# A change to a kernel

A Trainium2 kernel in raw Bass. Each change is traced through the code before it is run; then its result is given, and at the end why.

## The inputs

From the reference program:

~~~python
D_MODEL = 1024
BATCH = 1
SEQ = 1024
DEPTH = 1
MEM_LEN = 256
EPS = 1e-6
NEG = -1e30
MAX_POS_OFFSET = 4096
MLA_HEADS = 4
MLA_NOPE = 64
MLA_ROPE = 32
MLA_V = 64
MLA_Q_RANK = 192
MLA_KV_RANK = 128
MLA_OUT = MLA_HEADS * MLA_V
ROPE_THETA = 10000.0
LRU_WIDTH = 512
LRU_BLOCKS = 8
LRU_BLOCK = LRU_WIDTH // LRU_BLOCKS
CONV_W = 4
LRU_C = 8.0
DIFF_HEADS = 4
DIFF_DK = 32
DIFF_DV = 2 * DIFF_DK
DIFF_QK = DIFF_HEADS * 2 * DIFF_DK
DIFF_OUT = DIFF_HEADS * DIFF_DV
MIX_WIDTH = MLA_OUT + LRU_WIDTH + DIFF_OUT
IN_SPLITS = (
    MLA_Q_RANK,
    MLA_Q_RANK + MLA_KV_RANK,
    MLA_Q_RANK + MLA_KV_RANK + MLA_ROPE,
    MLA_Q_RANK + MLA_KV_RANK + MLA_ROPE + LRU_WIDTH,
    MLA_Q_RANK + MLA_KV_RANK + MLA_ROPE + 2 * LRU_WIDTH,
    MLA_Q_RANK + MLA_KV_RANK + MLA_ROPE + 2 * LRU_WIDTH + DIFF_QK,
    MLA_Q_RANK + MLA_KV_RANK + MLA_ROPE + 2 * LRU_WIDTH + 2 * DIFF_QK,
)
N_BUCKETS = 32
MAX_DIST = 128
CROSS_HEADS = 4
CROSS_DH = D_MODEL // CROSS_HEADS
~~~

The reference program's inputs, by name, type and shape:

~~~text
x: float32 [1, 1024, 1024]
mem: float32 [1, 256, 1024]
positions: int32 [1, 1024]
rel_bias: float32 [32, 4]
norm_mix: float32 [1, 1024]
w_in: float32 [1, 1024, 2144]
mla_q_norm: float32 [1, 192]
mla_w_uq: float32 [1, 192, 384]
mla_kv_norm: float32 [1, 128]
mla_w_ukv: float32 [1, 128, 512]
lru_conv_w: float32 [1, 4, 512]
lru_conv_b: float32 [1, 512]
lru_w_a: float32 [1, 8, 64, 64]
lru_b_a: float32 [1, 8, 64]
lru_w_x: float32 [1, 8, 64, 64]
lru_b_x: float32 [1, 8, 64]
lru_lambda: float32 [1, 512]
diff_lambda: float32 [1, 4, 32]
diff_norm: float32 [1, 64]
out_norm_mla: float32 [1, 256]
out_norm_lru: float32 [1, 512]
w_out: float32 [1, 1024, 1024]
norm_cross: float32 [1, 1024]
norm_mem: float32 [1, 1024]
w_cq: float32 [1, 1024, 1024]
w_ckv: float32 [1, 1024, 2048]
w_co: float32 [1, 1024, 1024]
norm_ffn: float32 [1, 1024]
peer_w_q: float32 [1, 1024, 1024]
peer_keys: float32 [1, 2, 128, 64]
peer_u: float32 [1, 16384, 1024]
peer_v: float32 [1, 16384, 1024]
norm_final: float32 [1024]
~~~

## The kernel

This version passes the check below. Parts that the changes do not touch are left out, as marked.

~~~python
import math
from contextlib import ExitStack
import concourse.bass as bass
import numpy as np
from concourse import mybir
F32 = mybir.dt.float32
I32 = mybir.dt.int32
U32 = mybir.dt.uint32
ALU = mybir.AluOpType
ACT = mybir.ActivationFunctionType
AX_X = mybir.AxisListType.X
P = 128
D = 1024
KT = D // P
SEQ = 1024
NB = SEQ // P
MEM = 256
MT = MEM // P
EPS = 1e-6
NEG = -1e30
MLA_H, NOPE, ROPE, MLA_V = 4, 64, 32, 64
Q_RANK, KV_RANK = 192, 128
MLA_SCALE = 1.0 / math.sqrt(NOPE + ROPE)
ROPE_THETA = 10000.0
LRU_W, LRU_G, CONV_W = 512, 64, 4
LT = LRU_W // P
DIFF_H, DK, DV = 4, 32, 64
DIFF_SCALE = 1.0 / math.sqrt(DK)
LAM_INIT = 0.8 - 0.6 * math.exp(-0.3 * 0)
CROSS_H = 4
CROSS_SCALE = 1.0 / math.sqrt(D // CROSS_H)
BUCKETS, MAX_DIST = 32, 128
HEADS, NKEYS, TOPK = 8, 128, 16
EXPERTS = HEADS * TOPK
HALF = 512
# ... lines 36 to 42 stand in the diff
BLOCK_SLICES = 2 * (IN_TILES + 4 * KT)
W_SHIFT = (-MEM_SLICES) % W_RING
BAND = 2 * SEQ - P
_COLS = [("mix", KT), ("cross", KT), ("mem", KT), ("ffn", KT), ("qn", 2), ("kvn", 1), ("yn", KT), ("conv_w", CONV_W * LT),
         ("conv_b", LT), ("gate_b", 2 * LT), ("lam", LT), ("freq", 1), ("sign", 1)]
COL, N_COLS = {}, 0
for _name, _n in _COLS:
    COL[_name] = N_COLS
    N_COLS += _n
def bucket_starts():
    exact = BUCKETS // 2
    out = [float(j) for j in range(1, exact + 1)]
    for j in range(1, BUCKETS - exact):
        out.append(float(math.ceil(exact * (MAX_DIST / exact) ** (j / (BUCKETS - exact)))))
    return out
TWO_PI_A = 6.28125
TWO_PI_B = float(np.float32(np.round((2 * math.pi - TWO_PI_A) * 2 ** 21) / 2 ** 21))
TWO_PI_C = 2 * math.pi - TWO_PI_A - TWO_PI_B
ROUND = 1.5 * 2.0 ** 23
PIECES = [("norm_mix", 1.5), ("project_0", 3.9), ("project_1", 5.9), ("project_2", 4.2), ("latents", 0.9),
          ("project_3", 4.2), ("project_4", 2.4), ("mla_up", 1.5), ("conv", 0.8), ("gates", 2.8), ("recur", 2.1),
          ("mla_0", 3.8), ("mla_1", 3.4), ("mla_2", 2.6), ("mla_3", 2.4), ("diff_0", 3.9), ("diff_1", 4.4),
          ("diff_2", 4.5), ("diff_3", 4.4), ("join", 1.4), ("mix_out", 8.9), ("norm_cross", 1.5), ("cross_q", 8.5),
          ("cross_scores", 0.8), ("cross_mix", 1.5), ("cross_out", 8.9), ("norm_ffn", 1.5), ("peer_q", 8.5),
          ("peer_scores", 1.5), ("top_0", 3.9), ("choose_0", 7.5), ("top_1", 5.0), ("choose_1", 9.0)]
FRONT_END = EXPERTS
def on_vector(j):
    return j % SHARE == SHARE - 1
def sum_index(j):
    return j - j // SHARE
def spans():
    total, done, out = sum(n for _, n in PIECES), 0, []
    for name, n in PIECES:
        out.append((name, FRONT_END * done / total, FRONT_END * (done + n) / total))
# ... lines 77 to 86 stand in the diff
FIRST = EXPERTS // 2
# ... lines 88 to 94 stand in the diff
        def pb(name, cols):
            return ctx.enter_context(nc.psum_tensor(name, [P, cols], F32))
        def sem(name):
# ... lines 98 to 103 stand in the diff
        cols = sb("cols", [P, N_COLS])
        ffn_row = sb("ffn_row", [P, D])
        wuq = sb("wuq", [P, 2, MLA_H * P])
        wukv = sb("wukv", [P, 2, MLA_H * NOPE])
        wgate = sb("wgate", [P, 2, LT, P])
        keys = sb("keys", [P, 2 * NKEYS])
        mem_k = sb("mem_k", [P, KT, MEM])
        mem_v = sb("mem_v", [P, MT, D])
        k_mla = sb("k_mla", [NOPE + ROPE, MLA_H, SEQ])
        v_mla = sb("v_mla", [P, NB, MLA_H * MLA_V])
        k_diff = sb("k_diff", [P, 2, SEQ])
        v_diff = sb("v_diff", [P, NB, DIFF_H * DV])
        x_next = sb("x_next", [P, D])
        x_cur = sb("x_cur", [P, D])
        h_cur = sb("h_cur", [P, D])
        xs = sb("xs", [P, D])
        hT = sb("hT", [P, KT, P])
        e0 = sb("e0", [P, D])
        e1 = sb("e1", [P, D])
        pT = sb("pT", [P, KT, P])
        bias_t = sb("bias_t", [P, 2, SEQ])
        x_in = bias_t[:, 1, :]
        feat_a = sb("feat_a", [P, KT * P])
        feat_b = sb("feat_b", [P, KT * P])
        conv_in = sb("conv_in", [P, LT, P + CONV_W - 1])
        rope_t = sb("rope_t", [NOPE + ROPE, 2, P])
        k_swap = sb("k_swap", [NOPE + ROPE, P])
        h_last = sb("h_last", [P, LT])
        small = sb("small", [P, 128])
        gates_c = sb("gates_c", [P, 2 * LT])
        lru_c = sb("lru_c", [P, 2 * LT])
        lam_t = sb("lam_t", [P, 8])
        pos_i = sb("pos_i", [P, NB], I32)
        pos_q = sb("pos_q", [P, NB])
# ... lines 138 to 145 stand in the diff
        coef = acts
        diag = sb("diag", [P, 4, P])
        out_stat = sb("out_stat", [P, 8])
        latent = feat_a[:, 0:3 * P].rearrange("p (a t) -> p a t", a=3)
        latent_n = feat_a[:, 3 * P:6 * P].rearrange("p (a t) -> p a t", a=3)
        q_diff = feat_a[:, 6 * P:8 * P].rearrange("p (a t) -> p a t", a=2)
        q_mla = feat_b[:, 0:4 * P].rearrange("p (a t) -> p a t", a=4)
        gelu_g = feat_b[:, 4 * P:8 * P].rearrange("p (a t) -> p a t", a=4)
        feat_q = feat_a[:, :].rearrange("p (a t) -> p a t", a=KT)
        cross_oT = feat_b[:, :].rearrange("p (a t) -> p a t", a=KT)
        lru_x = e0[:, 0:512].rearrange("p (a t) -> p a t", a=LT)
        lru_a = e0[:, 512:1024].rearrange("p (a t) -> p a t", a=LT)
        lru_t = e1[:, 0:512].rearrange("p (a t) -> p a t", a=LT)
        lru_i = e1[:, 512:1024].rearrange("p (a t) -> p a t", a=LT)
        table = dots[:, 0:BUCKETS * DIFF_H]
        steps_t = acts[:, 0:(BUCKETS - 1) * DIFF_H]
        top_v = feat_b[:, 0:256].rearrange("p (a k) -> p a k", k=TOPK)
        top_i = feat_b[:, 256:512].bitcast(U32).rearrange("p (a k) -> p a k", k=TOPK)
        top_f = feat_b[:, 512:768].rearrange("p (a k) -> p a k", k=TOPK)
        best_v = feat_b[:, 768:896].rearrange("p (a k) -> p a k", k=TOPK)
        best_i = feat_b[:, 896:1024].bitcast(U32).rearrange("p (a k) -> p a k", k=TOPK)
        pick = pT[:, 0:4, :]
        pick_i = pT[:, 4:6, :].bitcast(U32)
        ids_next, g_next = pT[:, 6, :].bitcast(U32), pT[:, 7, :]
        mem_t = rows[:, 14:16, :].rearrange("p a (k m) -> p (a k) m", m=MEM)
        near = SEQ - 2 * P
        band = [rows[:, 2 * h:2 * h + 2, :].rearrange("p a c -> p (a c)") for h in range(DIFF_H + 1)]
        ahead = rows[:, 13, :]
        gap, dist, hidden = ahead[:, 0:256], ahead[:, 256:512], ahead[:, 512:768]
        ps_sum = pb("ps_sum", D)
        ps_p = [pb("ps_p0", 512), pb("ps_p1", 512)]
        ps_s = pb("ps_s", D)
# ... lines 178 to 180 left out
        cols_in, rows_in, pos_in, mem_in = sem("cols_in"), sem("rows_in"), sem("pos_in"), sem("mem_in")
        consts_in = sem("consts_in")
        w_landed = [sem(f"w_landed{i}") for i in range(W_RING)]
        w_used = sem("w_used")
        consts_made = sem("consts_made")
        ones_made = sem("ones_made")
        ahead_made = sem("ahead_made")
        dve_step, act_step, pool_step = sem("dve_step"), sem("act_step"), sem("pool_step")
        band_step, near_step, any_step, top_step = (sem(n) for n in ("band_step", "near_step", "any_step", "top_step"))
        pre = {n: sem("pre_" + n) for n in
               ("square", "xs", "turned", "memT", "k_out", "v_out", "abs", "exp", "lamsum",
                "lamexp", "rope_arg", "rope_done", "rope_stored", "band", "stored", "flag", "steps", "gaps", "near")}
        x_landed, rope_landed = sem("x_landed"), sem("rope_landed")
        bias_landed, bias_used = [sem("bias_landed0"), sem("bias_landed1")], sem("bias_used")
        handed = sem("handed")
        squared, scaled, turned, hT_made = sem("squared"), sem("scaled"), sem("turned"), sem("hT_made")
        proj_out = [sem(f"proj_out{g}") for g in range(5)]
        lat_sq, lat_sum, lat_n = sem("lat_sq"), sem("lat_sum"), sem("lat_n")
        up_q, up_k, up_v, q_swap, q_nope, q_rope, k_rope, kv_out = (sem(n) for n in (
            "up_q", "up_k", "up_v", "q_swap", "q_nope", "q_rope", "k_rope", "kv_out"))
        conv_done, gate_ps, gate_out, decay_out, root_in, root_out = (sem(n) for n in (
            "conv_done", "gate_ps", "gate_out", "decay_out", "root_in", "root_out"))
        lru_sq, lru_sum, lru_done = sem("lru_sq"), sem("lru_sum"), sem("lru_done")
        s_ps, s_max, s_exp, w_done = sem("s_ps"), sem("s_max"), sem("s_exp"), sem("w_done")
        p_turned, pT_made, pv_ps = sem("p_turned"), sem("pT_made"), sem("pv_ps")
        y_made, y_turned, yT_made = sem("y_made"), sem("y_turned"), sem("yT_made")
        out_added = sem("out_added")
        q_out = sem("q_out")
        c_ps, c_max, c_exp, c_norm, c_turned, c_pT, co_ps, co_out = (sem(n) for n in (
            "c_ps", "c_max", "c_exp", "c_norm", "c_turned", "c_pT", "co_ps", "co_out"))
# ... lines 211 to 219 stand in the diff
        fin_sum, fin_sq, fin_made, fin_stored = sem("fin_sum"), sem("fin_sq"), sem("fin_made"), sem("fin_stored")
        class Steps:
            def __init__(self, semaphore):
                self.sem, self.origin, self.n = semaphore, 0, 0
            def start(self, origin):
                self.origin, self.n = origin, 0
            def note(self, ins):
                ins.then_inc(self.sem, 1)
                self.n += 1
            def settle(self, eng):
                eng.wait_ge(self.sem, self.origin + self.n)
            def run(self, eng, ins):
                self.note(ins)
                self.settle(eng)
        def ge(eng, semaphore, value):
            if isinstance(value, int) and value <= 0:
                return
            eng.wait_ge(semaphore, value)
# ... lines 238 to 243 left out
        class Pace:
            def __init__(self, position):
                self.position, self.at, self.bp = position, 0, None
                self.first = self.last = 0
            def start(self, bp):
                self.at, self.bp = 0, bp
            def to(self, r):
                if self.bp is not None:
                    for p in range(self.at, r):
                        self.position(self.bp, p)
# ... lines 254 to 262 left out
        def counter(eng, name):
            reg = eng.alloc_register(name)
            eng.reg_mov(reg, 0)
            return reg
        wide = [NB]
        def key_tiles(b):
            return 2 if isinstance(b, int) else wide[0]
        def wait_more(eng, semaphore, waited, n):
            eng.wait_ge(semaphore, eng.snap(waited) + n)
            eng.reg_add(waited, waited, n)
        block = ctx.enter_context(nc.Block())
        @block.sync
        def _(sp):
            def load_w(i, n):
                slot = (i + W_SHIFT) % W_RING if isinstance(n, int) and n < MEM_SLICES else (i - MEM_SLICES) % W_RING
                ge(sp, w_used, n - W_RING + 1)
# ... lines 279 to 284 left out
            sp.dma_start(rows[:, 11, :].bitcast(I32), positions.partition_broadcast(P)).then_inc(pos_in, 16)
            sp.dma_start(pos_i[:, :], pos_cols).then_inc(pos_in, 16)
            sp.dma_start(table[:, :], rel_bias.partition_broadcast(P)).then_inc(rows_in, 16)
            sp.dma_start(g_cur[:, 0:4 * DK], diff_lambda.partition_broadcast(P)).then_inc(rows_in, 16)
# ... lines 289 to 303 left out
            def store_mask():
# ... lines 305 to 311 left out
                with sp.Else():
                    for reg, value in ((row_at, 0), (col_at, 0), (row_step, P), (col_step, 0)):
                        sp.reg_mov(reg, value)
                    with sp.Fori(0, NB) as b:
                        for h in range(DIFF_H + 1):
                            sp.wait_ge(ones_made, 1)
                            sp.wait_ge(pre["band"], b * (DIFF_H + 1) + (h + 1))
                            sp.dma_start(bias_d[h, bass.ds(b * P, P), 0:SEQ], rows[:, h, :]).then_inc(pre["stored"], 16)
                    sp.wait_ge(pre["stored"], 16 * NB * (DIFF_H + 1))
                sp.nop()
            def store_band(h, n):
                sp.dma_start(bias_d[h, 0:P, :], rows[:, 2 * h:2 * h + 2, :].rearrange("p a c -> p (a c)")[:, 0:BAND])\
                  .then_inc(pre["stored"], 16)
                sp.wait_ge(pre["stored"], 16 * n)
            def store_biases():
# ... lines 327 to 331 left out
                with sp.Else():
                    sp.nop()
                sp.nop()
# ... lines 335 to 337 left out
            def load_bias(b, h):
                turn = (h + 1) % (DIFF_H + 1)
                at, left = sp.snap(row_at, min_val=0, max_val=SEQ - P), sp.snap(col_at, min_val=0, max_val=SEQ - P)
# ... lines 341 to 343 left out
                else:
                    ge(sp, bias_used, b * (DIFF_H + 1) + max(turn - 1, 0))
                sp.dma_start(bias_t[:, turn % 2, :], bias_d[h, bass.ds(at, P), bass.ds(left, SEQ)]).then_inc(bias_landed[turn % 2], 16)
# ... lines 347 to 349 left out
            def load_x(b):
# ... lines 351 to 353 left out
                ge(sp, bias_used, b * (DIFF_H + 1) - 1)
                sp.dma_start(x_in[:, :], x[bass.ds(b * P, P), :]).then_inc(x_landed, 16)
            def load_rope(b):
                sp.wait_ge(ones_made, 1)
                ge(sp, q_rope, b)
                ge(sp, k_rope, b)
                sp.dma_start(rope_t[NOPE:NOPE + ROPE, :, :],
                             rope_d[:, :, bass.ds(b * P, P)].rearrange("c r t -> r c t")).then_inc(rope_landed, 16)
# ... lines 362 to 391 left out
            def load_gain(b):
                sp.wait_ge(ones_made, 1)
                sp.wait_ge(ids_handed, 2 * b + 2)
                sp.dma_start(e1[:, :], final_gain.partition_broadcast(P)).then_inc(gain_landed, 16)
            pace = Pace(None)
            pace.run(front, 0)
            with sp.Fori(1, NB) as b:
                pace.run(front, b)
                load_gain(b)
            sp.wait_ge(fin_stored, 16 * NB)
        @block.gpsimd
        def _(pool):
            pool.memset(ident[:, :], 0.0).then_inc(pool_step, 1)
            pool.iota(iota_i[:, :], [[1, TOPK]], base=0, channel_multiplier=0).then_inc(consts_made, 1)
            pool.iota(rows[:, 13, :].bitcast(I32), [[1, SEQ]], base=0, channel_multiplier=-1).then_inc(consts_made, 1)
            pool.wait_ge(pool_step, 1)
            pool.affine_select(out=ident[:, :], in_=ident[:, :], compare_op=ALU.not_equal, fill=1.0, base=0,
# ... lines 409 to 442 stand in the diff
                wait()
                for j, start in enumerate(bucket_starts()):
                    for m, h in zip(mask, heads):
                        add(pool.tensor_scalar(m, dist, start, steps_t[:, j * DIFF_H + h:j * DIFF_H + h + 1], ALU.is_ge, ALU.mult))
                    wait()
                    for m, d in zip(mask, dst):
                        add(pool.tensor_tensor(d, d, m, ALU.add))
                    wait()
            pool.wait_ge(consts_made, 3)
            pool.tensor_copy(ahead, ahead.bitcast(I32)).then_inc(ahead_made, 1)
            pool.wait_ge(ahead_made, 1)
            pool.wait_ge(pre["steps"], 1)
            pool.wait_ge(pre["flag"], 1)
            jumps = pool.alloc_register("jumps_pool")
            pool.reg_load(jumps, flag[0:1, 0:1])
            with pool.If_eq(jumps, 0):
                band_steps = Steps(band_step)
                mask = [rows[:, 10, h * 256:(h + 1) * 256] for h in range(DIFF_H)]
# ... lines 461 to 468 left out
                pool.nop().then_inc(pre["gaps"], 1)
# ... lines 470 to 478 left out
            with pool.Else():
                dist_any, hidden_any = rows[:, 5, :], rows[:, 11, :]
                mask = [rows[:, 6 + h, :] for h in range(DIFF_H)]
                tiles = [rows[:, h, :] for h in range(DIFF_H + 1)]
                first_ahead, own = lam_t[:, 6:7], lam_t[:, 7:8]
                any_waited, noted = counter(pool, "any_waited"), [0]
# ... lines 485 to 490 left out
                stored_waited = counter(pool, "stored_waited")
# ... lines 492 to 494 left out
                with pool.Fori(0, NB) as b:
                    add(pool.tensor_copy(own, pos_q[:, bass.ds(b, 1)]))
                    wait()
                    add(pool.tensor_scalar(dist_any, rows[:, 12, :], own, -1.0, ALU.subtract, ALU.mult))
                    wait()
                    add(pool.tensor_scalar(dist_any, dist_any, 0.0, None, ALU.max))
                    add(pool.memset(tiles[DIFF_H], 0.0))
                    wait()
                    bias_of(add, wait, dist_any, mask, tiles[0:DIFF_H], range(DIFF_H))
                    add(pool.tensor_scalar(hidden_any, ahead, first_ahead, NEG, ALU.is_gt, ALU.mult))
                    wait()
                    add(pool.tensor_scalar(first_ahead, first_ahead, float(P), None, ALU.add))
                    wait()
                    for h in range(DIFF_H + 1):
                        pool.tensor_tensor(tiles[h], tiles[h], hidden_any, ALU.add).then_inc(pre["band"], 1)
                    wait_more(pool, pre["stored"], stored_waited, 16 * (DIFF_H + 1))
# ... lines 511 to 524 stand in the diff
        def _(pe):
            def mem_slice(i):
                slot = (i + W_SHIFT) % W_RING
                before = sum(1 for j in range(i) if (j + W_SHIFT) % W_RING == slot)
                pe.wait_ge(w_landed[slot], 16 * (before + 1))
                return w_ring[:, slot, :]
            uses0 = [sum(1 for j in range(MEM_SLICES) if (j + W_SHIFT) % W_RING == s) for s in range(W_RING)]
            def block_slice(b, i):
                slot = i % W_RING
                pe.wait_ge(w_landed[slot], 16 * (BLOCK_SLICES // W_RING) * b + 16 * (uses0[slot] + i // W_RING + 1))
                return w_ring[:, slot, :]
            pe.wait_ge(consts_made, 3)
            for t in range(MT):
                pe.wait_ge(pre["xs"], t + 1)
                for g in range(2):
                    if t:
                        pe.wait_ge(pre["memT"], 2 * (t - 1) + g + 1)
# ... lines 542 to 545 left out
            for f in range(KT):
                if f >= 4 and f % 2 == 0:
                    pe.wait_ge(pre["k_out"], f // 2 - 1)
                for half in range(2):
                    w = mem_slice(2 * f + half).rearrange("p (k c) -> p k c", k=4)
                    for k in range(4):
                        kt = 4 * half + k
# ... lines 553 to 571 left out
            def col_tile(b, i, dst):
                for half in range(2):
                    w = block_slice(b, 2 * i + half).rearrange("p (k c) -> p k c", k=4)
                    for k in range(4):
                        kt = 4 * half + k
                        ins = pe.matmul(dst, w[:, k, :], hT[:, kt, :], start=(kt == 0), stop=(kt == KT - 1))
                    ins.then_inc(w_used, 1)
            def project(b, g, first, n):
# ... lines 580 to 583 left out
                for i in range(n):
# ... lines 585 to 588 left out
                    else:
                        for half in range(2):
                            w = block_slice(b, 2 * (first + i) + half).rearrange("p (k c) -> p k c", k=4)
                            for k in range(4):
                                kt = 4 * half + k
# ... lines 594 to 638 left out
            def scores(b, n):
                ge(pe, s_max, 12 * b + n)
                for c0, c1 in key_spans(b):
                    if n < MLA_H:
                        ins = pe.matmul(ps_s[:, c0:c1], q_mla[0:NOPE + ROPE, n, :], k_mla[:, n, c0:c1], start=True, stop=True)
                    else:
                        half = n - MLA_H
                        r = DK * (half % 4)
                        ins = pe.matmul(ps_s[:, c0:c1], q_diff[r:r + DK, half // 4, :], k_diff[r:r + DK, half // 4, c0:c1],
# ... lines 648 to 735 left out
                        ins = pe.matmul(ps_s[:, h * 2 * NKEYS:(h + 1) * 2 * NKEYS], feat_q[:, 4 * g + h, :], keys[:, :],
                                        start=True, stop=True)
                    ins.then_inc(k_ps, 1)
            front = {
                "norm_mix": lambda b: turn_x(b, 0), "latents": latents, "mla_up": mla_up, "gates": gates, "recur": recur,
                "join": join, "mix_out": mix_out, "norm_cross": lambda b: turn_x(b, 1),
                "cross_q": lambda b: queries(b, 0, 25), "cross_scores": cross_scores, "cross_mix": cross_mix,
                "cross_out": cross_out, "norm_ffn": lambda b: turn_x(b, 2), "peer_q": lambda b: queries(b, 1, 41),
                "peer_scores": peer_scores,
            }
            for g, (first, n) in enumerate([(0, 3), (3, 4), (7, 4), (11, 4), (15, 2)]):
                front[f"project_{g}"] = lambda b, g=g, first=first, n=n: project(b, g, first, n)
            for h in range(4):
                front[f"mla_{h}"] = lambda b, h=h: mla(b, h)
                front[f"diff_{h}"] = lambda b, h=h: diff(b, h)
            def add_row(bp, p):
                j = p - SUM_LAG
# ... lines 753 to 759 stand in the diff
                        ins = pe.matmul(ps_sum[:, c * 512:(c + 1) * 512], diag[:, n % 4, :], v_rows[:, j % G_RING, c * 512:(c + 1) * 512],
                                        start=(n == 0), stop=(n == SUM_ROWS - 1), skip_group_check=True)
                    ins.then_inc(v_used, 1)
            pace = Pace(add_row)
            pe.nop().then_inc(v_used, SUM_SLOTS)
            pe.wait_ge(consts_in, 80)
            pe.wait_ge(ones_made, 1)
            pace.run(front, 0)
            for first, last, wide[0] in LOOPS:
                with pe.Fori(first, last) as b:
                    pace.start(b - 1)
                    pace.run(front, b)
                    pace.to(END)
            pace.start(NB - 1)
            pace.to(END)
        @block.scalar
        def _(act):
            def copy(dst, src, scale=1.0):
                return act.activation(dst, src, ACT.Copy, scale=scale)
            def square_x(b, n):
                if n == 0:
                    act.wait_ge(x_landed, 16 * b + 16)
                    ge(act, handed, b)
# ... lines 783 to 799 left out
            for c in range(2):
# ... lines 801 to 804 left out
                if c == 0:
                    act.nop().then_inc(pre["rope_done"], 1)
# ... lines 807 to 820 left out
            def project_1(b):
# ... lines 822 to 824 left out
                copy(k_diff[:, :, bass.ds(b * P, P)], ps_p[1][:, 2 * P:4 * P].rearrange("p (a t) -> p a t", a=2)).then_inc(proj_out[1], 1)
# ... lines 826 to 833 left out
            def project_4(b):
                pace.part(1)
                act.wait_ge(w_used, products(b, 34))
                copy(v_diff[:, bass.ds(b, 1), :].rearrange("p a c -> p (a c)"), ps_p[0][:, 0:2 * P]).then_inc(proj_out[4], 1)
            def mla_up(b):
# ... lines 839 to 842 left out
                copy(k_mla[0:NOPE, :, bass.ds(b * P, P)], ps_p[0][0:NOPE, :].rearrange("p (a t) -> p a t", a=MLA_H)).then_inc(kv_out, 1)
                act.wait_ge(up_v, b + 1)
                copy(v_mla[:, bass.ds(b, 1), :].rearrange("p a c -> p (a c)"), ps_t[1][:, 0:MLA_H * MLA_V]).then_inc(kv_out, 1)
# ... lines 846 to 906 left out
                for g in range(2):
                    act.wait_ge(k_ps, 2 * b + g + 1)
                    copy((e0, e1)[g][:, :], ps_s[:, :]).then_inc(k_out, 1)
            def choose(b):
                pace.part(0.5)
                act.wait_ge(g_arg, b + 1)
                act.activation(g_next[:, :], g_next[:, :], ACT.Exp).then_inc(g_exp, 1)
            front = {
                "norm_mix": lambda b: None if isinstance(b, int) else square_x(b, 0), "project_0": project_0, "project_1": project_1, "project_2": project_2,
                "project_3": project_3, "project_4": project_4, "mla_up": mla_up, "gates": gates,
                "norm_cross": lambda b: square_x(b, 1), "cross_q": lambda b: queries(b, 0), "cross_scores": cross_scores,
                "cross_mix": cross_mix, "norm_ffn": lambda b: square_x(b, 2), "peer_q": lambda b: queries(b, 1),
                "peer_scores": peer_scores, "choose_1": choose,
            }
            for h in range(4):
                front[f"mla_{h}"] = lambda b, h=h: mla(b, h)
                front[f"diff_{h}"] = lambda b, h=h: diff(b, h)
# ... lines 924 to 930 stand in the diff
                    n = sum_index(j)
                    if j % STEP == 0:
                        act.wait_ge(coef_made, bp * STEPS + (j // STEP + 1))
                    act.wait_ge(v_used, bp * SUM_ROWS + (n + SUM_SLOTS - 3))
                    act.activation(diag[:, n % 4, :], ident[:, :], ACT.Copy, scale=coef[:, j:j + 1]).then_inc(diag_made, 1)
            def finish(bp):
                act.wait_ge(fin_sum, bp + 1)
                act.activation(e0[:, :], x_cur[:, :], ACT.Square, accum_out=out_stat[:, 0:1]).then_inc(fin_sq, 1)
                act.wait_ge(ones_made, 1)
                act.wait_ge(fin_made, bp + 1)
                act.dma_start(out[bass.ds(bp * P, P), :], x_cur[:, :]).then_inc(fin_stored, 16)
            pace = Pace(position)
            pace.run(front, 0)
            for first, last, wide[0] in LOOPS:
                with act.Fori(first, last) as b:
                    pace.start(b - 1)
                    pace.run(front, b)
                    pace.to(END)
                    finish(b - 1)
            pace.start(NB - 1)
            pace.to(END)
            finish(NB - 1)
        @block.vector
        def _(dve):
            steps = Steps(dve_step)
            scores_waited, keys_waited, top_waited = (counter(dve, n) for n in ("scores_waited", "keys_waited", "top_waited"))
# ... lines 957 to 967 left out
            for t in range(MT):
                dve.wait_ge(pre["square"], t + 1)
                run(dve.tensor_scalar(small[:, 2:3], small[:, t:t + 1], 1.0 / D, EPS, ALU.mult, ALU.add))
# ... lines 971 to 988 left out
            pos_k = rows[:, 11, :]
            run(dve.tensor_copy(pos_q[:, :], pos_i[:, :]))
            run(dve.tensor_copy(rows[:, 12, :], pos_k.bitcast(I32)))
            pos_k = rows[:, 12, :]
            run(dve.tensor_tensor(rows[:, 11, 0:SEQ - 1], pos_k[:, 1:], pos_k[:, 0:SEQ - 1], ALU.subtract))
            run(dve.tensor_scalar(rows[:, 11, 0:SEQ - 1], rows[:, 11, 0:SEQ - 1], 1.0, None, ALU.not_equal))
            run(dve.tensor_reduce(small[:, 5:6], rows[:, 11, 0:SEQ - 1], AX_X, ALU.max))
            run(dve.tensor_copy(flag[:, :], small[:, 5:6]))
            dve.nop().then_inc(pre["flag"], 1)
            r = slice(NOPE, NOPE + ROPE)
            angle, turns = rows[r, 11, :], e0[r, :]
            run(dve.tensor_scalar(angle, pos_k[r, :], cols[r, COL["freq"]:COL["freq"] + 1], None, ALU.mult))
            for c, t in enumerate((x_cur[r, :], h_cur[r, :])):
# ... lines 1002 to 1009 left out
                pi = float(np.nextafter(np.float32(math.pi), np.float32(0)))
                run(dve.tensor_scalar(t, t, pi, -pi, ALU.min, ALU.max))
                dve.nop().then_inc(pre["rope_arg"], 1)
# ... lines 1013 to 1033 left out
            def near_biases(heads):
# ... lines 1035 to 1049 left out
                with dve.Else():
                    dve.nop()
                dve.nop()
            def scale_x(b, n):
                pace.part(0.3)
                dve.wait_ge(squared, 3 * b + n + 1)
                run(dve.tensor_scalar(small[:, 4:5], small[:, n:n + 1], 1.0 / D, EPS, ALU.mult, ALU.add))
# ... lines 1057 to 1086 left out
            def mla_up(b):
# ... lines 1088 to 1091 left out
                dve.tensor_tensor(k_mla[rr, :, bass.ds(b * P, P)], bc(pT[rr, 3:4, :], [ROPE, MLA_H, P]),
# ... lines 1093 to 1147 left out
            def mla(b, h):
# ... lines 1149 to 1154 left out
                if h == MLA_H - 2:
                    dve.nop().then_inc(bias_used, 1)
            def diff(b, h):
# ... lines 1158 to 1165 left out
                dve.nop().then_inc(bias_used, 1)
# ... lines 1167 to 1237 left out
            def choose(b, g):
# ... lines 1239 to 1257 left out
                run(dve.tensor_copy(pick[:, 0:2, c4], pick_i[:, :, c4]))
                for c in range(2):
                    pace.part(0.5 + 0.25 * c)
                    place = pick[:, c, c4].rearrange("p (h k) -> p h k", h=4)
                    found = pick[:, 2 + c, c4].rearrange("p (h k) -> p h k", h=4)
                    run(dve.tensor_tensor(pairs, bc(place.unsqueeze(3), wide_shape),
                                          bc(iota_f[:, :].unsqueeze(1).unsqueeze(1), wide_shape), ALU.is_equal))
                    pace.part(0.58 + 0.25 * c)
                    run(dve.tensor_tensor(pairs, pairs, bc(tf[:, hs, c, :].unsqueeze(2), wide_shape), ALU.mult))
                    pace.part(0.66 + 0.25 * c)
                    run(dve.tensor_reduce(found, pairs, AX_X, ALU.add))
                run(dve.scalar_tensor_tensor(ids_next[:, c4], pick[:, 2, c4], float(NKEYS), pick[:, 3, c4], ALU.mult, ALU.add))
                if g == 0:
                    hand_first_ids(b)
                    return
                dve.wait_ge(g_exp, b + 1)
                run(dve.tensor_reduce(small[:, 106:106 + HEADS], g3, AX_X, ALU.add))
# ... lines 1275 to 1297 stand in the diff
                "recur": recur, "join": join, "mix_out": lambda b: add_out(b, 34), "norm_cross": lambda b: norm(b, 1, "cross"),
                "cross_scores": cross_scores, "cross_mix": cross_mix, "cross_out": lambda b: add_out(b, 66),
                "norm_ffn": lambda b: norm(b, 2, "ffn"), "top_0": lambda b: top(b, 0), "top_1": lambda b: top(b, 1),
                "choose_0": lambda b: choose(b, 0), "choose_1": lambda b: choose(b, 1),
            }
            for h in range(4):
# ... lines 1304 to 1310 stand in the diff
                if EARLY <= p < EXPERTS:
                    multiply_row(bp, p)
                if EXPERTS <= p < EXPERTS + EARLY and not isinstance(bp, int):
# ... lines 1314 to 1320 stand in the diff
                       .then_inc(v_added, 1)
                done = p - GATE_LAG
                if done >= STEP and done % STEP == 0 and done <= EXPERTS:
                    s = done // STEP - 1
                    dve.wait_ge(acts_made, bp * STEPS + s + 1)
                    a = slice(s * STEP, (s + 1) * STEP)
                    dve.tensor_tensor(coef[:, a], g_cur[:, a], acts[:, a], ALU.mult).then_inc(coef_made, 1)
            def finish(bp):
                dve.wait_ge(v_used, bp * SUM_ROWS + (SUM_ROWS + SUM_SLOTS))
                dve.wait_ge(v_added, bp * (EXPERTS // SHARE) + (EXPERTS + G_RING) // SHARE)
                dve.tensor_tensor(x_cur[:, :], x_cur[:, :], ps_sum[:, :], ALU.add).then_inc(fin_sum, 1)
                dve.wait_ge(fin_sq, bp + 1)
                run(dve.tensor_scalar(out_stat[:, 1:2], out_stat[:, 0:1], 1.0 / D, EPS, ALU.mult, ALU.add))
                rsqrt(out_stat[:, 2:3], out_stat[:, 1:2], out_stat[:, 3:4])
                dve.wait_ge(gain_landed, 16 * bp + (0 if isinstance(bp, int) else 16))
                dve.scalar_tensor_tensor(x_cur[:, :], x_cur[:, :], out_stat[:, 2:3], e1[:, :], ALU.mult, ALU.mult)\
# ... lines 1337 to 1343 stand in the diff
            scale_x(0, 0)
            scale_steps += steps.n
            near_biases(range(VECTOR_HEADS - 1))
            prologue_steps = steps.n - scale_steps
            pace.run(front, 0)
            hand_ids(0)
            for p in range(EARLY):
                multiply_row(0, p)
            hand_over(0)
            first_steps = steps.n - prologue_steps
            finish_steps = 12
            for first, last, wide[0] in LOOPS:
                with dve.Fori(first, last) as b:
                    steps.start(b * (first_steps + finish_steps) + (prologue_steps - finish_steps))
                    pace.start(b - 1)
                    pace.run(front, b)
                    hand_ids(b)
# ... lines 1361 to 1364 left out
            pace.start(NB - 1)
            steps.start(prologue_steps + NB * first_steps + (NB - 1) * finish_steps)
            pace.to(END)
            finish(NB - 1)
def kernel(x, mem, positions, rel_bias, norm_mix, w_in, mla_q_norm, mla_w_uq, mla_kv_norm, mla_w_ukv, lru_conv_w, lru_conv_b,
           lru_w_a, lru_b_a, lru_w_x, lru_b_x, lru_lambda, diff_lambda, diff_norm, out_norm_mla, out_norm_lru, w_out,
           norm_cross, norm_mem, w_cq, w_ckv, w_co, norm_ffn, peer_w_q, peer_keys, peer_u, peer_v, norm_final):
    import concourse.bacc as bacc
    from concourse.bass_utils import run_bass_kernel_spmd
    A = np.asarray
    def column_slices(w):
        n = w.shape[1] // P
        return w.reshape(2, 4, P, n, P).transpose(3, 0, 2, 1, 4).reshape(2 * n, P, HALF)
    def row_slices(w):
        return w.reshape(KT, P, 2, HALF).transpose(2, 0, 1, 3).reshape(2 * KT, P, HALF)
    def swapped(w):
        return np.concatenate([w[..., ROPE // 2:], w[..., :ROPE // 2]], axis=-1)
    w = A(w_in)[0]
    at = np.cumsum([0, Q_RANK, KV_RANK, ROPE, LRU_W, LRU_W, 256, 256, 256])
    c_q, c_kv, k_r, x_l, g_l, q_d, k_d, v_d = (w[:, at[i]:at[i + 1]] for i in range(8))
    w_in_own = np.concatenate([c_q, k_r, swapped(k_r), c_kv, q_d, k_d, x_l, g_l, v_d], axis=1)
    ckv = A(w_ckv)[0]
    wstream = np.concatenate([column_slices(ckv[:, :D]), row_slices(ckv[:, D:]), column_slices(w_in_own), row_slices(A(w_out)[0]),
                              column_slices(A(w_cq)[0]), row_slices(A(w_co)[0]), column_slices(A(peer_w_q)[0])])
    columns = np.zeros((P, N_COLS), np.float32)
    def put(name, a, rows=P):
        a = A(a).reshape(-1, rows).T
        columns[0:rows, COL[name]:COL[name] + a.shape[1]] = a
# ... lines 1393 to 1395 left out
    columns[:, COL["qn"]] = A(mla_q_norm)[0, 0:P]
    columns[0:Q_RANK - P, COL["qn"] + 1] = A(mla_q_norm)[0, P:]
    dn = A(diff_norm)[0]
    put("yn", np.concatenate([A(out_norm_mla)[0], A(out_norm_lru)[0], dn, dn, dn, dn]))
    put("gate_b", np.concatenate([A(lru_b_a).reshape(-1), A(lru_b_x).reshape(-1)]))
    freq = np.float32(ROPE_THETA) ** (-np.arange(0, ROPE, 2, dtype=np.float32) / np.float32(ROPE))
    columns[NOPE:NOPE + ROPE, COL["freq"]] = np.concatenate([freq, freq])
    columns[NOPE:NOPE + ROPE, COL["sign"]] = np.repeat(np.float32([-1, 1]), ROPE // 2)
    uq = A(mla_w_uq)[0].reshape(Q_RANK, MLA_H, NOPE + ROPE)
    uq = np.concatenate([uq, swapped(uq[:, :, NOPE:])], axis=2).reshape(Q_RANK, MLA_H * P)
    w_uq = np.zeros((P, 2, MLA_H * P), np.float32)
    w_uq[:, 0] = uq[0:P]
    w_uq[0:Q_RANK - P, 1] = uq[P:]
    ukv = A(mla_w_ukv)[0].reshape(KV_RANK, MLA_H, 2, NOPE)
    w_ukv = ukv.transpose(0, 2, 1, 3).reshape(KV_RANK, 2, MLA_H * NOPE)
    w_gates = np.zeros((P, 2, LT, P), np.float32)
    for a, g in enumerate((A(lru_w_a)[0], A(lru_w_x)[0])):
        for i in range(LRU_W // LRU_G):
            r = (i % 2) * LRU_G
            w_gates[r:r + LRU_G, a, i // 2, r:r + LRU_G] = g[i]
    pk = A(peer_keys)[0]
    keys_t = np.zeros((P, 2 * NKEYS), np.float32)
    keys_t[0:64, 0:NKEYS] = pk[0].T
    keys_t[64:128, NKEYS:] = pk[1].T
    ins = {
# ... lines 1421 to 1428 stand in the diff
    aps = {k: nc.dram_tensor("in_" + k, v.shape, mybir.dt.from_np(v.dtype), kind="ExternalInput").ap() for k, v in ins.items()}
    out = nc.dram_tensor("out", (SEQ, D), F32, kind="ExternalOutput").ap()
    program(nc, *aps.values(), out)
    r = run_bass_kernel_spmd(nc, [{"in_" + k: v for k, v in ins.items()}], core_ids=[0])
    return r.results[0]["out"].reshape(1, SEQ, D)
~~~

## The check

Each version is built for the chip and then run in the instruction-level simulator with its race detector on. The run must end, and the outputs must be finite and agree with the reference within bounds. A version can fail by a data race, a semaphore race, a deadlock, NaN or inf, wrong values, a read of memory that it has not written, or a refusal by the build. The simulator fills memory that was never written with NaN and refuses most reads of bytes that still belong to an earlier tile. The race detector takes semaphore waits and drains, with what follows from them, as order. Queue order serves between TensorE's matmuls and transposes, except in the row-tile case below; on another engine it does not order a compute instruction's write after an earlier compute instruction's read, whatever the distance. It also counts as data races, when nothing orders them, two engines on one PSUM bank and 32-partition quadrant, reads included; two matmuls from different row tiles of one tiling mode into one bank and quadrant; and two Pool instructions in which different Q7 cores both read or both write the same 16 partitions, the cores being counted from each operand's start partition. A wait on an engine's compute instruction covers its earlier compute instructions. Most reads of SBUF or PSUM bytes last written under another tensor's name are refused, padding included.

## Change 1, to the kernel above

~~~diff
--- before.py
+++ after.py
@@ -36,7 +36,7 @@
 VECTOR_HEADS = 3
 W_RING = 7
 G_RING = 8
-STEP = 8
+STEP = 2
 STEPS = EXPERTS // STEP
 IN_TILES = 17
 MEM_SLICES = 4 * KT
@@ -77,10 +77,9 @@
         done += n
     return out
 LOOPS = [(1, 4, 4), (4, 6, 6), (6, NB, NB)]
-GATE_LAG = 1
-DIAG_LAG = STEP + 2
-SUM_LAG = STEP + 3
-GATHER_LAG = STEP + 4
+GATE_LAG = 0
+DIAG_LAG = STEP
+SUM_LAG = STEP + 1
 SHARE = 8
 SUM_ROWS = EXPERTS - EXPERTS // SHARE
 SUM_SLOTS = G_RING - G_RING // SHARE
@@ -88,7 +87,7 @@
 EARLY = G_RING
 END = EXPERTS + SUM_LAG
 def program(nc, x, wstream, columns, w_uq, w_ukv, w_gates, keys_t, ffn_gain, final_gain, mem, positions, pos_cols,
-            rel_bias, diff_lambda, peer_u, peer_v, out):
+            rel_bias, diff_lambda, peer_uv, out):
     with ExitStack() as ctx:
         def sb(name, shape, dt=F32):
             return ctx.enter_context(nc.sbuf_tensor(name, shape, dt))
@@ -98,6 +97,7 @@
             return ctx.enter_context(nc.semaphore(name))
         rows = sb("rows", [P, 2 * G_RING, D])
         u_rows, v_rows = rows[:, 0:G_RING, :], rows[:, G_RING:2 * G_RING, :]
+        uv_rows = rows[:, :, :].rearrange("p (c s) d -> p c s d", c=2)
         w_ring = sb("w_ring", [P, W_RING, HALF])
         ident = sb("ident", [P, P])
         ones = sb("ones", [P, P])
@@ -138,8 +138,7 @@
         flag = sb("flag", [P, 1], I32)
         iota_i = sb("iota_i", [P, TOPK], I32)
         iota_f = sb("iota_f", [P, TOPK])
-        ids_u = sb("ids_u", [P, EXPERTS], U32)
-        ids_v = sb("ids_v", [P, EXPERTS], U32)
+        ids = sb("ids", [P, EXPERTS], U32)
         g_cur = sb("g_cur", [P, EXPERTS])
         dots = sb("dots", [P, EXPERTS])
         acts = sb("acts", [P, EXPERTS])
@@ -211,9 +210,8 @@
         k_ps, k_out = sem("key_ps"), sem("key_out")
         g_arg, g_exp = sem("g_arg"), sem("g_exp")
         x_copied, gain_landed = sem("x_copied"), sem("gain_landed")
-        x_handed, ids_handed, v_ids_handed = sem("x_handed"), sem("ids_handed"), sem("v_ids_handed")
-        u_landed = [sem(f"u_landed{i}") for i in range(G_RING)]
-        v_landed = [sem(f"v_landed{i}") for i in range(G_RING)]
+        x_handed, ids_handed = sem("x_handed"), sem("ids_handed")
+        landed = [sem(f"landed{i}") for i in range(G_RING)]
         u_used, v_used = sem("u_used"), sem("v_used")
         v_added = sem("v_added")
         acts_made, coef_made, diag_made = sem("acts_made"), sem("coef_made"), sem("diag_made")
@@ -409,34 +407,19 @@
                                pattern=[[-1, P]], channel_multiplier=1).then_inc(consts_made, 1)
             for t in (k_mla, v_mla, k_diff, v_diff, conv_in, h_last):
                 pool.memset(t[tuple(slice(None) for _ in t.shape)], 0.0).then_inc(consts_made, 1)
-            u_waited, v_waited, v_added_waited, ids_waited, v_ids_waited = (counter(pool, n) for n in (
-                "u_waited", "v_waited", "v_added_waited", "ids_waited", "v_ids_waited"))
-            def gather_u(j):
-                wait_more(pool, u_used, u_waited, 1)
-                pool.indirect_dma_start(u_rows[:, j % G_RING, :], None, peer_u,
-                                        bass.IndirectOffsetOnAxis(ap=ids_u[:, j:j + 1], axis=0)).then_inc(u_landed[j % G_RING], 16)
-            def gather_v(j):
+            v_waited, v_added_waited, ids_waited = (counter(pool, n) for n in ("v_waited", "v_added_waited", "ids_waited"))
+            def gather(j):
                 if on_vector(j):
                     wait_more(pool, v_added, v_added_waited, 1)
                 else:
                     wait_more(pool, v_used, v_waited, 1)
-                pool.indirect_dma_start(v_rows[:, j % G_RING, :], None, peer_v,
-                                        bass.IndirectOffsetOnAxis(ap=ids_v[:, j:j + 1], axis=0)).then_inc(v_landed[j % G_RING], 16)
-            def retrieve(more):
-                wait_more(pool, ids_handed, ids_waited, 1)
-                for i in range(G_RING, EXPERTS):
-                    gather_u(i)
-                    if i == GATHER_LAG:
-                        wait_more(pool, v_ids_handed, v_ids_waited, 1)
-                    if i >= GATHER_LAG:
-                        gather_v(i - GATHER_LAG)
-                for j in range(EXPERTS - GATHER_LAG, EXPERTS):
-                    k = j - (EXPERTS - GATHER_LAG)
-                    if more and k == 0:
-                        wait_more(pool, ids_handed, ids_waited, 1)
-                    if more and k < G_RING:
-                        gather_u(k)
-                    gather_v(j)
+                pool.indirect_dma_start(uv_rows[:, :, j % G_RING, :], None, peer_uv,
+                                        bass.IndirectOffsetOnAxis(ap=ids[:, j:j + 1], axis=0)).then_inc(landed[j % G_RING], 16)
+            def retrieve(b):
+                for half in range(2):
+                    wait_more(pool, ids_handed, ids_waited, 1)
+                    for j in range(half * FIRST, (half + 1) * FIRST):
+                        gather(j)
             def bias_of(add, wait, dist, mask, dst, heads):
                 for d, h in zip(dst, heads):
                     add(pool.tensor_scalar(d, dist, 0.0, table[:, h:h + 1], ALU.mult, ALU.add))
@@ -511,14 +494,9 @@
             pool.nop()
             pool.wait_ge(pre["rope_done"], 2)
             pool.wait_ge(pre["v_out"], 4)
-            wait_more(pool, ids_handed, ids_waited, 1)
-            for k in range(G_RING):
-                gather_u(k)
-            with pool.Fori(0, NB - 1):
-                retrieve(True)
-            retrieve(False)
-            u_last, v_last, v_added_last = pool.snap(u_waited), pool.snap(v_waited), pool.snap(v_added_waited)
-            pool.wait_ge(u_used, u_last)
+            with pool.Fori(0, NB) as b:
+                retrieve(b)
+            v_last, v_added_last = pool.snap(v_waited), pool.snap(v_added_waited)
             pool.wait_ge(v_used, v_last)
             pool.wait_ge(v_added, v_added_last)
         @block.tensor
@@ -753,7 +731,7 @@
                 if j >= 0 and not on_vector(j):
                     n = sum_index(j)
                     pe.wait_ge(diag_made, bp * SUM_ROWS + n + 1)
-                    pe.wait_ge(v_landed[j % G_RING], bp * (16 * EXPERTS // G_RING) + 16 * (j // G_RING + 1))
+                    pe.wait_ge(landed[j % G_RING], bp * (16 * EXPERTS // G_RING) + 16 * (j // G_RING + 1))
                     if j == 0:
                         ge(pe, fin_sum, bp)
                     for c in range(2):
@@ -924,7 +902,7 @@
             def position(bp, p):
                 if p % STEP == STEP - 1 and p < EXPERTS:
                     s = p // STEP
-                    act.wait_ge(u_used, bp * EXPERTS + (G_RING + (s + 1) * STEP))
+                    act.wait_ge(u_used, bp * EXPERTS + (s + 1) * STEP)
                     act.activation(acts[:, s * STEP:(s + 1) * STEP], dots[:, s * STEP:(s + 1) * STEP], ACT.Gelu).then_inc(acts_made, 1)
                 j = p - DIAG_LAG
                 if 0 <= j < EXPERTS and not on_vector(j):
@@ -1275,23 +1253,20 @@
                 run(dve.reciprocal(small[:, 114:114 + HEADS], small[:, 106:106 + HEADS]))
                 run(dve.tensor_tensor(g3, g3, bc(small[:, 114:114 + HEADS].unsqueeze(2), [P, HEADS, TOPK]), ALU.mult))
             def hand_first_ids(b):
-                dve.tensor_copy(ids_u[:, 0:FIRST], ids_next[:, 0:FIRST]).then_inc(ids_handed, 1)
+                dve.tensor_copy(ids[:, 0:FIRST], ids_next[:, 0:FIRST]).then_inc(ids_handed, 1)
             def hand_ids(b):
                 if isinstance(b, int):
                     dve.wait_ge(pre["rope_stored"], 32)
-                dve.wait_ge(u_used, b * EXPERTS + G_RING)
-                dve.tensor_copy(ids_u[:, FIRST:], ids_next[:, FIRST:]).then_inc(ids_handed, 1)
+                ge(dve, u_used, b * EXPERTS)
+                dve.tensor_copy(ids[:, FIRST:], ids_next[:, FIRST:]).then_inc(ids_handed, 1)
                 dve.tensor_tensor(h_cur[:, :], xs[:, :], ffn_row[:, :], ALU.mult).then_inc(handed, 1)
                 dve.wait_ge(handed, b + 1)
             def hand_over(b):
-                dve.wait_ge(v_used, b * SUM_ROWS + SUM_SLOTS)
-                dve.tensor_copy(ids_v[:, :], ids_next[:, :]).then_inc(v_ids_handed, 1)
                 ge(dve, coef_made, b * STEPS)
                 steps.note(dve.tensor_copy(g_cur[:, :], g_next[:, :]))
                 ge(dve, fin_stored, 16 * b)
                 dve.tensor_copy(x_cur[:, :], x_next[:, :]).then_inc(x_handed, 1)
                 dve.wait_ge(x_handed, b + 1)
-                dve.wait_ge(v_ids_handed, b + 1)
                 steps.settle(dve)
             front = {
                 "norm_mix": lambda b: norm(b, 0, "mix"), "latents": latents, "mla_up": mla_up, "conv": conv, "gates": gates,
@@ -1304,7 +1279,7 @@
                 front[f"mla_{h}"] = lambda b, h=h: mla(b, h)
                 front[f"diff_{h}"] = lambda b, h=h: diff(b, h)
             def multiply_row(bp, p):
-                dve.wait_ge(u_landed[p % G_RING], bp * (16 * EXPERTS // G_RING) + 16 * (p // G_RING + 1))
+                dve.wait_ge(landed[p % G_RING], bp * (16 * EXPERTS // G_RING) + 16 * (p // G_RING + 1))
                 row = u_rows[:, p % G_RING, :]
                 dve.tensor_tensor_reduce(row, row, h_cur[:, :], 1.0, 0.0, ALU.mult, ALU.add, dots[:, p:p + 1]).then_inc(u_used, 1)
             def position(bp, p):
@@ -1314,7 +1289,6 @@
                     multiply_row(bp + 1, p - EXPERTS)
                 j = p - SUM_LAG
                 if j >= 0 and on_vector(j):
-                    dve.wait_ge(v_landed[j % G_RING], bp * (16 * EXPERTS // G_RING) + 16 * (j // G_RING + 1))
                     dve.wait_ge(v_added, bp * (EXPERTS // SHARE) + (j + G_RING) // SHARE)
                     dve.wait_ge(coef_made, bp * STEPS + (j // STEP + 1))
                     dve.scalar_tensor_tensor(x_cur[:, :], v_rows[:, j % G_RING, :], coef[:, j:j + 1], x_cur[:, :], ALU.mult, ALU.add)\
@@ -1337,7 +1311,6 @@
                    .then_inc(fin_made, 1)
             dve.wait_ge(consts_in, 80)
             dve.wait_ge(consts_made, 9)
-            dve.nop().then_inc(u_used, G_RING)
             dve.nop().then_inc(v_added, G_RING // SHARE)
             pace = Pace(position)
             scale_steps = -steps.n
@@ -1421,8 +1394,8 @@
         "x": A(x)[0], "wstream": wstream, "columns": columns, "w_uq": w_uq, "w_ukv": w_ukv, "w_gates": w_gates, "keys_t": keys_t,
         "ffn_gain": A(norm_ffn)[0], "final_gain": A(norm_final), "mem": A(mem)[0], "positions": A(positions)[0],
         "pos_cols": A(positions)[0].reshape(NB, P).T,
-        "rel_bias": A(rel_bias).reshape(-1), "diff_lambda": A(diff_lambda)[0].reshape(-1), "peer_u": A(peer_u)[0],
-        "peer_v": A(peer_v)[0],
+        "rel_bias": A(rel_bias).reshape(-1), "diff_lambda": A(diff_lambda)[0].reshape(-1),
+        "peer_uv": np.stack([A(peer_u)[0], A(peer_v)[0]], axis=1),
     }
     ins = {k: np.ascontiguousarray(v) for k, v in ins.items()}
     nc = bacc.Bacc("TRN2", target_bir_lowering=False, num_devices=1)
~~~

### Trace

1. The hunks, in order.
 - `STEP` goes 8 to 2, so `STEPS` becomes 64.
 - `GATE_LAG` 0, `DIAG_LAG` 2, `SUM_LAG` 3; `GATHER_LAG` is gone. `END = EXPERTS + SUM_LAG` and `EARLY = G_RING` are context.
 - The program argument `peer_uv` replaces `peer_u`, `peer_v`.
 - `uv_rows` is a `[P, 2, 8, D]` view of `rows`.
 - `ids` replaces `ids_u`, `ids_v`.
 - `landed[8]` replaces `u_landed`, `v_landed`; `v_ids_handed` is gone.
 - Pool: one `gather(j)` gated by `v_used` or `v_added`; `retrieve(b)` runs two halves of 64.
 - Pool tail: `Fori(0, NB)`, with no final `u_used` wait.
 - PE and DVE wait on `landed`; ACT waits `u_used` without the `G_RING` offset.
 - `hand_first_ids`, `hand_ids` and `hand_over` use `ids`; the vector sum loses its landing wait.
 - The `u_used` credit of 8 is removed.
 - The host stacks u and v on axis 1.

2. Operand of the gather. The destination `uv_rows[:, :, j % G_RING, :]` is `[P, 2, D]`: for slot j it names `rows` row j and row 8+j, the same bytes as `u_rows[:, j]` and `v_rows[:, j]`. The source is `(experts, 2, D)` with the index on axis 0, so an index picks u and v of one expert, 2048 floats. Only dim 0 steps partitions, as the Trainium skill's SBUF page requires. All views lie in the tensor `rows`, so the names agree. Space shrinks by one `[P, 128]` tensor.

3. Does the new gather overwrite prologue bytes in rows 8 to 15? Previously v gathers waited for `v_ids_handed`, given in `hand_over`. Now gather 0 needs `ids_handed` 1, `v_used` 1 and the earlier `rope_done` 2, `v_out` 4. The `mem_t` rows 14 and 15 are read by PE before the v outputs; `wait_ge(pre["v_out"], 4)` covers that. Rows 11 to 13 are used by DVE in its prologue, and `hand_first_ids` is a later DVE instruction, covering earlier ones. Bands are stored by SP, and `store_band` has `sp.wait_ge(pre["stored"], 16 * n)`; the mask store's lines are mostly left out. DVE reaches `choose_0` of block 0 only after its bias work there; the lines that wait for the landed bias are also left out. No printed line shows an overlap.

4. Can gather j overwrite u row j-8 before its multiply? The Pool wait is on v only. For j=8: `v_used` must reach 8, i.e. 7 credits plus row 0's sum. PE's sum waits `diag_made` 1; ACT's diag waits `coef_made` 1; DVE's coef waits `acts_made` 1; ACT's Gelu waits `u_used` 2. Multiply 0 is therefore ordered before it. For j=15, `v_added` 2 comes from row 7's vector add, whose `coef_made` wait of 4 stands behind Gelu step 3 and `u_used` 8. The chain closes this.

5. Does the deleted landing wait on DVE matter? Row 7 is summed at p=10; its landing was awaited in `multiply_row(.., 7)`, and for j=127 at p=127. The same semaphore now covers both halves of one DMA, and the full 16 means all data landed, per the Trainium skill's DMA page.

6. Index overwrites. `hand_first_ids(b)` writes `ids[:, 0:64]` in `choose_0`, without a wait. Its start follows the pieces list: the total is near 133 and the pieces before `choose_0` sum to about 111, so p is about 107. DVE has by then awaited landings up to rows past 64, so gathers 0 to 63 are complete. The second half waits `ge(dve, u_used, b * EXPERTS)`: for b=1, 128, reached by 8 prologue multiplies plus positions 8 to 127 of the front. No conflict.

7. Steady order in block bp=0. p=2: `done = 2`, s=0, `acts_made` 1; ACT issued Gelu 0 at p=1 with `u_used` 2, met because the prologue multiplied rows 0 to 7 (`for p in range(EARLY)`). p=8: multiply 8 needs gather 8, which needs row 0's sum at PE position 3. p=128: s=63 needs `u_used` 128, met. The last vector row 127 falls at p=130. `END` = 128+3 = 131, so p=130 is included and sums complete.

8. Early multiplies for the next block. DVE's `position` has `if EXPERTS <= p < EXPERTS + EARLY and not isinstance(bp, int)`: then `multiply_row(bp + 1, p - EXPERTS)`. All eight rows need p=128 to 135. Before, `END` was 128+11 = 139, which contained them. Now `END` is 131. Do positions 131 to 135 still run? `Pace.to(r)` walks `range(self.at, r)`. PE and ACT print `pace.to(END)` in their loops; DVE's own call in the loop lies in lines 1361 to 1364, left out. The DVE call printed after the loop is `pace.to(END)` too. The diff touches none of these lines, and no other bound on positions is printed. With `END`, only p=128, 129, 130 run, giving rows 0, 1, 2 of the next block.

9. Do rows 3 to 7 get multiplied elsewhere? The normal branch is `if EARLY <= p < EXPERTS`, which begins at row 8. The prologue loop is `multiply_row(0, p)`, block 0 only. So rows 3 to 7 of block 1 are not multiplied by any printed line.

10. Consequence in the iteration b=2, bp=1. `u_used` at its start is 128+3 = 131. ACT p=1: needs 130, met. ACT p=3, s=1: needs 128+4 = 132, not met, and ACT stops. DVE p=2: s=0 passes. DVE p=3: no multiply. DVE p=4: `done = 4`, s=1, waits `acts_made` 64+2 = 66. Multiply 8, the next `u_used` increment, sits at p=8, behind this wait on the same in-order engine. ACT waits for DVE and DVE for ACT. PE waits for `diag_made`, Pool for `v_used`, SP for its later steps: the run stops.

11. Could something fail earlier, in block 0 or 1? The diag ring: ACT waits `v_used` of n+4, that is, row n-4 summed, for four slots; row 4 needs 8, i.e. row 0's sum. `dots` columns 0 to 2 rewritten at p=128 to 130 follow DVE's own waits on `acts_made` for their Gelu reads. `acts` steps rewritten for block 1 follow `u_used` 130, a DVE increment later than its vector reads of `coef[:, 7]`. `hand_over` dropped only the `ids_v` copy and its two waits; the `x_cur` copy still follows `finish`. `finish_steps` is untouched, since multiplies are not counted by `Steps`.

12. Weighing. One fault was found: `END` shrank below `EXPERTS + EARLY`, leaving five rows per block without a multiply, so the Gelu of step 1 of block 1 waits for an increment queued behind its own consumer. It holds on every schedule if DVE's unseen loop call uses `END` as the printed ones do. No race or bad read precedes it on printed lines. The forecast is a deadlock in the second pass of the pipelined loop.

Verdict before the run: it deadlocks (chance of passing: 8 in 100).

### Result

The version was refused by the build.

~~~text
AssertionError: indirect_dma_start: the out AP [[16384, 128], [8192, 2], [1, 1024]] is on the non-indexed side and has 3 dims, but the non-indexed side may have at most two, [partitions, one contiguous run]. For a deeper pattern TRN2 leaves rows unwritten or writes the wrong cells. Merge the free dims (for example `t[:].rearrange("p a b -> p (a b)")`), drop a size-1 dim, or issue one indirect DMA per run.
  line 400, in program: @block.gpsimd
  line 498, in _: retrieve(b)
  line 422, in retrieve: gather(j)
  line 416, in gather: pool.indirect_dma_start(uv_rows[:, :, j % G_RING, :], None, peer_uv,
~~~

## Trying a fix

The assertion names the gather's out AP, [[16384, 128], [8192, 2], [1, 1024]]. 16384 is 16 rows of 1024, the pitch of `rows`. The change's `uv_rows` splits it as "p (c s) d", so the u and v parts of slot j stand 8 * 1024 = 8192 elements apart: two runs, where one is allowed. A repair that keeps one gather per expert must make each slot 2048 adjacent floats; pairing rows 2j and 2j+1 does so, and the other way is two DMAs. The u and v views and the table, joined along its columns, follow. Steps 8 to 10 found a second fault: `END` became 131, below `EXPERTS + EARLY` = 136. Raising `SUM_LAG` to 8 would put row 7's vector sum behind multiply 15 at p=15, so `END` is raised and PE's row bounded instead.

~~~diff
--- before.py
+++ after.py
@@ -86,5 +86,5 @@
 FIRST = EXPERTS // 2
 EARLY = G_RING
-END = EXPERTS + SUM_LAG
+END = EXPERTS + max(SUM_LAG, EARLY)
 def program(nc, x, wstream, columns, w_uq, w_ukv, w_gates, keys_t, ffn_gain, final_gain, mem, positions, pos_cols,
             rel_bias, diff_lambda, peer_uv, out):
@@ -97,6 +97,6 @@
             return ctx.enter_context(nc.semaphore(name))
         rows = sb("rows", [P, 2 * G_RING, D])
-        u_rows, v_rows = rows[:, 0:G_RING, :], rows[:, G_RING:2 * G_RING, :]
-        uv_rows = rows[:, :, :].rearrange("p (c s) d -> p c s d", c=2)
+        uv_rows = rows[:, :, :].rearrange("p (s c) d -> p s (c d)", c=2)
+        u_rows, v_rows = uv_rows[:, :, 0:D], uv_rows[:, :, D:2 * D]
         w_ring = sb("w_ring", [P, W_RING, HALF])
         ident = sb("ident", [P, P])
@@ -414,5 +414,5 @@
                 else:
                     wait_more(pool, v_used, v_waited, 1)
-                pool.indirect_dma_start(uv_rows[:, :, j % G_RING, :], None, peer_uv,
+                pool.indirect_dma_start(uv_rows[:, j % G_RING, :], None, peer_uv,
                                         bass.IndirectOffsetOnAxis(ap=ids[:, j:j + 1], axis=0)).then_inc(landed[j % G_RING], 16)
             def retrieve(b):
@@ -729,5 +729,5 @@
             def add_row(bp, p):
                 j = p - SUM_LAG
-                if j >= 0 and not on_vector(j):
+                if 0 <= j < EXPERTS and not on_vector(j):
                     n = sum_index(j)
                     pe.wait_ge(diag_made, bp * SUM_ROWS + n + 1)
@@ -1396,5 +1396,5 @@
         "pos_cols": A(positions)[0].reshape(NB, P).T,
         "rel_bias": A(rel_bias).reshape(-1), "diff_lambda": A(diff_lambda)[0].reshape(-1),
-        "peer_uv": np.stack([A(peer_u)[0], A(peer_v)[0]], axis=1),
+        "peer_uv": np.concatenate([A(peer_u)[0], A(peer_v)[0]], axis=1),
     }
     ins = {k: np.ascontiguousarray(v) for k, v in ins.items()}
~~~

The out AP becomes 128 partitions by one run of 2048, and the table rows match it; no space is added. `END` = 136 admits all eight early multiplies; PE stops at row 127, and DVE's next vector row, 135, would need p=138. The risks are left-out uses of the two row views, prologue bytes still in use when the gathers begin, and unseen pacing: multiply j+8 now waits for the sum of row j. A pass is somewhat likelier than not. Chance of passing: 62 in 100.

The patched version passed the check.

The run confirms that the build takes one run of 2048 per slot and that the patched kernel passes; it was not run on a chip. The patch cures the refusal and keeps the single gather. The `END` and PE hunks had no run of their own, so the second fault is not proven. They add five positions. DVE's `if j >= 0 and on_vector(j):` still lacks an upper bound, harmless while `END` is 136.

## Why change 1 failed

The rule comes from the message: the non-indexed side of an indirect DMA may hold only the partitions and one contiguous run. In the kernel before the change, `gather_u` and `gather_v` each wrote one row of `rows`, so both met it. No wait could help, because the fault lies in the layout and not in the order of events.

On a chip. The build refuses this version, so no program exists and nothing reaches a chip.

The trace in hindsight. Step 2 went wrong. It noted that `uv_rows[:, :, j % G_RING, :]` is `[P, 2, D]` with halves in rows j and 8 + j, then closed on "Only dim 0 steps partitions". That rule is real, but it does not establish that an indirect DMA accepts a split destination; this was assumed. Step 12 and the verdict therefore forecast the wrong failure: a deadlock in the run, where the build refuses the version first.

Step 1 says that `hand_over` uses `ids`. It does not: as step 11 says, it only loses the `ids_v` copy and two waits.

Step 6 misadds: `PIECES` totals 128.0, not about 133, and 106.5 precedes `choose_0`, not about 111. Its position of about 107 still stands.

Steps 8 to 10 name a second fault that no run showed. It rests on the DVE loop call, left out, stopping at `END` as the printed calls do. The patched version does not have it: positions 128 to 135 all lie below its `END`, so all eight early multiplies run even if that call stops there.

To carry over. When a change alters the non-indexed side of an indirect DMA, as merging two gathers does here, write out that side's access pattern as [step, count] pairs and check that, besides partitions, it is one contiguous run, as the message requires.
